# A change to a kernel

A Trainium2 kernel in Tile. Each change is traced through the code before it is run; then its result is given, and at the end why.

## The inputs

From the reference program:

~~~python
D_MODEL = 2048
BATCH = 1
SEQ = 256
DEPTH = 2
N_MEM = 256
EPS = 1e-6
SC_WIDTH = 1024
SC_KERNEL = 3
SSD_HEADS = 32
SSD_HEAD_DIM = 64
SSD_WIDTH = SSD_HEADS * SSD_HEAD_DIM
SSD_STATE = 128
SSD_GROUPS = 4
SSD_CONV = 4
SSD_CHUNK = 128
SSD_CONV_DIM = SSD_WIDTH + 2 * SSD_GROUPS * SSD_STATE
DT_MIN = 0.001
DT_MAX = 0.1
MLA_HEADS = 16
MLA_Q_RANK = 768
MLA_KV_RANK = 512
MLA_NOPE = 128
MLA_ROPE = 64
MLA_V = 128
MLA_WIDTH = MLA_HEADS * MLA_V
ROPE_THETA = 10000.0
Q_BLOCK = 128
MEM_HEADS = 4
MEM_HEAD_DIM = 128
MEM_WIDTH = MEM_HEADS * MEM_HEAD_DIM
EVEN_SPLITS = (SC_WIDTH, SC_WIDTH, SC_WIDTH, SC_WIDTH,
               SSD_WIDTH, SSD_CONV_DIM, SSD_HEADS, MEM_WIDTH, MEM_WIDTH)
EVEN_IN = sum(EVEN_SPLITS)
EVEN_OUT = SC_WIDTH + SSD_WIDTH + MEM_WIDTH
ODD_SPLITS = (MLA_Q_RANK, MLA_KV_RANK, MLA_ROPE, MLA_WIDTH, MEM_WIDTH, MEM_WIDTH)
ODD_IN = sum(ODD_SPLITS)
ODD_OUT = MLA_WIDTH + MEM_WIDTH
DEPTH_2 = 1
CHUNK = 64
N_MIXERS = 4
D_FF = 4 * D_MODEL
LRU_C = 8.0
def setup_inputs(seed=0):
    out = dict(first_inputs(seed))
    for name, value in second_inputs(seed + 1).items():
        if name != "x":
            out[name + "_2"] = value
    return out
def setup_inputs(seed=0):
    import zlib
    import numpy as np
    out = dict(_drawn_inputs(seed))
    spreads = {}
    factors = {'mem_norm_w': 8.0,
     'ssd_conv_b': 4.463,
     'norm1_w': 4.374,
     'mla_q_norm_w': 8.0,
     'mla_kv_norm_w': 6.811,
     'norm2_2': 3.304,
     'final_norm_2': 2.883,
     'ret_gn_gain_2': 5.112}
    for name, (base, spread) in spreads.items():
        noise = np.random.default_rng([zlib.crc32(name.encode()), seed]).standard_normal(out[name].shape)
        drawn = base * np.exp(spread * noise) if base else spread * noise
        out[name] = __import__('jax').numpy.asarray(drawn.astype(out[name].dtype))
    for name, factor in factors.items():
        out[name] = (out[name] * factor).astype(out[name].dtype)
    return out
~~~

## The kernel

This version passes the check below. Parts that the changes do not touch are left out, as marked.

~~~python
import numpy as np
import concourse.bass as bass
import concourse.tile as tile
from concourse import mybir
from concourse._compat import with_exitstack
F32 = mybir.dt.float32
F32R = mybir.dt.float32r
I32 = mybir.dt.int32
AF = mybir.ActivationFunctionType
ALU = mybir.AluOpType
AX = mybir.AxisListType
PSUM = bass.MemoryType.PSUM
D = 2048
T = 256
EPS = 1e-6
N_UNIT = 29
N_HALF = 13
N_SPLIT = 4
AHEAD = 2
MLP_PARTS = (6, 5, 5)
def rows(n, k0=0):
    return [(k0 + k, min(4, n - k)) for k in range(0, n, 4)]
def make_plan():
    plan = []
    def put(key, w, groups, c0, n=512, cols=None):
        plan.append((key, w, groups, np.arange(c0, c0 + n) if cols is None else cols))
    def put_a(key, w, c0):
        for i in range(2):
            put(key + (i,), w, [(0, 8), (8, 8)], c0 + i * 256, 256)
    k16 = rows(16)
    put(("mv", 0), "mem_v0", [(0, 1), (1, 1), (2, 2)] + rows(12, 4), 0)
    put_a(("mk", 0), "mem_k0", 0)
    put(("mv", 1), "mem_v1", k16, 0)
    put_a(("mk", 1), "mem_k1", 0)
    for i in range(3):
        put(("dtm", i), "w_in0", k16, 9216 + i * 352, 352)
    put_a(("B",), "w_in0", 8192)
    put_a(("C",), "w_in0", 8704)
    for g in range(4):
        put_a(("xs", g), "w_in0", 6144 + g * 512)
        put_a(("sz", g), "w_in0", 4096 + g * 512)
    for j in range(2):
        for what, c0 in (("c", 1024), ("v", 2048), ("z", 3072), ("b", 0)):
            put_a(("sc", what, j), "w_in0", c0 + j * 512)
    for cb in range(4):
        put(("out0", cb), "w_out0", rows(4, 24) + rows(16, 8) + rows(8), cb * 512)
    for j in range(2):
        put(("cq", j), "w_in1", k16, j * 384, 384)
    for j in range(2):
        put(("ck", j), "w_in1", k16, 768 + j * 288, 288)
    put_a(("mq",), "w_in1", 3392)
    put_a(("mz",), "w_in1", 3904)
    r = np.arange(128)
    for pr in range(8):
        b = pr * 384
        put(("uq", pr), "mla_w_uq", rows(6), 0,
            cols=np.concatenate([b + r, b + 192 + r, b + 128 + r[:64], b + 320 + r[:64]]))
        b = pr * 512
        put(("ukv", pr), "mla_w_ukv", rows(4), 0,
            cols=np.concatenate([b + r, b + 256 + r, b + 128 + r, b + 384 + r]))
        if pr % 2:
            put_a(("zc", pr // 2), "w_in1", 1344 + pr // 2 * 512)
    for cb in range(4):
        put(("out1", cb), "w_out1", [(16, 4)] + rows(16), cb * 512)
    def ret_pair(pr):
        put_a(("q", pr), "ret_w_in_2", pr * 512)
        put_a(("k", pr), "ret_w_in_2", 2048 + pr * 512)
        for h in (2 * pr, 2 * pr + 1):
            put(("v", h), "ret_w_in_2", k16, 4096 + h * 512)
            put(("g", h), "ret_w_in_2", k16, 8192 + h * 512)
    def ret_out(pr):
        for cb in range(4):
            put(("rout", pr, cb), "ret_w_out_2", rows(8, pr * 8), cb * 512)
    ret_pair(0)
    for pr in range(1, 4):
        ret_pair(pr)
        ret_out(pr - 1)
    ret_out(3)
    j0 = 0
    for i, n in enumerate(MLP_PARTS):
        for j in range(j0, j0 + n):
            put_a(("up", j), "mlp_w_up_2", j * 512)
        for cb in range(4):
            put(("down", i, cb), "mlp_w_down_2", rows(4 * n, 4 * j0), cb * 512)
        j0 += n
    return plan
PLAN = make_plan()
VECS = [("mem_norm_w", 16), ("norm0_w", 16), ("norm1_w", 16), ("final_norm_w", 16), ("norm1_2", 16),
        ("norm2_2", 16), ("ssd_norm_w", 16), ("mla_q_norm_w", 6), ("mla_kv_norm_w", 4),
        ("sc_conv_w", 24), ("ssd_conv_w", 96), ("ssd_conv_b", 24), ("ret_gn_gain_2", 32)]
NVEC = sum(n for _, n in VECS)
# ... lines 92 to 94 left out
    def __init__(self, ap):
        self.ap = ap
@with_exitstack
def block_kernel(ctx, tc, a, out):
    nc = tc.nc
    wraw = ctx.enter_context(tc.tile_pool(name="wraw", bufs=3))
    wsp = ctx.enter_context(tc.tile_pool(name="wsp", bufs=N_SPLIT))
    cst = ctx.enter_context(tc.tile_pool(name="cst", bufs=1))
    unit = ctx.enter_context(tc.tile_pool(name="unit", bufs=N_UNIT))
    half = ctx.enter_context(tc.tile_pool(name="half", bufs=N_HALF))
    tiny = ctx.enter_context(tc.tile_pool(name="tiny", bufs=24))
    psg = ctx.enter_context(tc.tile_pool(name="psg", bufs=2, space=PSUM))
    psb = ctx.enter_context(tc.tile_pool(name="psb", bufs=4, space=PSUM))
    serial = [0]
    free_banks = [4]
    def nm(s):
        serial[0] += 1
        return f"{s}_{serial[0]}"
    def U(shape, dt=F32, name="u"):
        return unit.tile(shape, dt, tag="u", name=nm(name))
    def H(shape, dt=F32, name="h"):
        return half.tile(shape, dt, tag="h", name=nm(name))
    def S(shape, name="s"):
        return tiny.tile(shape, F32, tag="t", name=nm(name))
    def C(shape, name, dt=F32):
        return cst.tile(shape, dt, name=name)
    def bank(shape, name):
        while free_banks[0] == 0:
            yield
        free_banks[0] -= 1
        return psb.tile(shape, F32, tag="b", name=nm(name))
    def rel():
        free_banks[0] += 1
    def wait(n):
        for _ in range(n):
            yield
    def tt(o, x, y, op):
        nc.vector.tensor_tensor(o, x, y, op)
    def ts(o, x, s1, s2, o1, o2=None):
        if s2 is None:
            nc.vector.tensor_scalar(o, x, s1, None, o1)
        else:
            nc.vector.tensor_scalar(o, x, s1, s2, o1, o2)
    def stt(o, x, s, y, o1, o2):
        nc.vector.scalar_tensor_tensor(o, x, s, y, o1, o2)
    def act(o, x, f, **kw):
        nc.scalar.activation(o, x, f, **kw)
    def mm(o, l, r, start, stop=True):
        nc.tensor.matmul(o, l, r, start=start, stop=stop, skip_group_check=True)
    def flat(ap):
        n = "abcd"[:ap.ndim - 1]
        return ap.rearrange(f"p {' '.join(n)} -> p ({' '.join(n)})")
    def split_to(hi, lo, x):
        nc.scalar.copy(hi, x)
        tt(lo, x, hi.bitcast(F32), ALU.subtract)
    sq = C([128, 3, 128], "sq")
    ident, tri, cmask = (sq[:, i, :] for i in range(3))
# ... lines 152 to 168 left out
    def col(name, i):
        return pv[:, voff[name] + i:voff[name] + i + 1]
# ... lines 171 to 179 left out
    class Feat:
        def __init__(self, name):
            self.name = name
            self.t = {}
            self.done = set()
        def alloc(self, u, nk=4):
            for k in range(0, nk, 2):
                self.t[u * 2 + k // 2] = U([128, 2, 2, 256], F32R, self.name)
        def hi(self, kt, n=1):
            t = self.t[kt // 2]
            return t[:, kt % 2, 0, :] if n == 1 else t[:, :, 0, :]
        def lo(self, kt, n=1):
            t = self.t[kt // 2]
            return t[:, kt % 2, 1, :] if n == 1 else t[:, :, 1, :]
        def both(self, kt):
            return self.t[kt // 2][:, kt % 2, :, :].rearrange("p a c -> p (a c)")
        def mark(self, u, k0=0, n=4):
            self.done.update(u * 4 + k for k in range(k0, k0 + n))
        def write(self, kt, src, n=1):
            split_to(self.hi(kt, n), self.lo(kt, n), src)
        def write_scaled(self, kt, n, src, w):
            for k in range(n):
                act(self.hi(kt + k), src(k), AF.Copy, scale=w(k))
            for k in range(n):
                stt(self.lo(kt + k), src(k), w(k), self.hi(kt + k).bitcast(F32), ALU.mult, ALU.subtract)
    def lay_a(nf):
        def f(ps):
            return [("A", ps[:, i, :], (i * 128, (i + 1) * 128), i, 0) for i in range(nf)]
        return f
    def lay_uq(ps):
        v = flat(ps)
        return [("A3", v[:, i * 256:(i + 1) * 256], (i * 128, (i + 1) * 128), i // 2, 0) for i in range(3)]
    def lay_b(ncols):
        def f(ps):
            return [("B", ps[:, t, 0:ncols], (0, ncols), t, t) for t in range(2)]
        return f
    def lay_ukv(ps):
        return ([("A3", ps[:, 0, h * 256:(h + 1) * 256], (h * 128, h * 128 + 128), 0, 0) for h in range(2)]
                + [("B", ps[:, 1, t * 256:(t + 1) * 256], (256, 512), 1, t) for t in range(2)])
    halves = {}
    def merged(post):
        def make(key, i):
            def f(ps):
                low = H([128, 2, 256], F32, "low")
                nc.scalar.copy(low, ps[:, :, 256:512])
                yield
                if key not in halves:
                    halves[key] = [U([128, 4, 256], F32, "blk"), 0]
                u = halves[key][0]
                tt(u[:, 2 * i:2 * i + 2, :], ps[:, :, 0:256], low, ALU.add)
                halves[key][1] += 1
                if halves[key][1] == 2:
                    halves.pop(key)
                    yield
                    yield from post(u)
            return f
        return make
    def add_job(entry, x, layout, post):
        key, w, groups, cols = entry
        job = Job()
        job.key, job.x, job.layout, job.post, job.ncols = key, x, layout, post, len(cols)
        job.ps, job.started = None, set()
        job.first = len(subs)
        for gi, (k0, nk) in enumerate(groups):
            off = woff.get(w, 0)
            n = 128 * nk * job.ncols
# ... lines 246 to 248 left out
            for s0 in range(0, nk, step):
                s = Job()
                s.job, s.gi, s.k0, s.nk, s.s0, s.src = job, gi, k0, nk, s0, src
                s.n = min(step, nk - s0)
                s.first = gi == 0 and s0 == 0
                s.last = gi == len(groups) - 1 and s0 + s.n >= nk
                subs.append(s)
        by_key[key] = job
    def emit_dma(m):
        s = subs[m]
        if m in pre_dma:
            pre_dma[m]()
        if s.s0 == 0:
            raw = wraw.tile([128, 2048], F32, tag="raw", name=nm("raw"))
            v = raw[:, 0:s.nk * s.job.ncols]
            (nc.scalar if m == 3 else nc.sync).dma_start(v, s.src)
            raws[(s.job.key, s.gi)] = v.rearrange("p (k c) -> p k c", c=s.job.ncols)
    def emit_split(m):
        s = subs[m]
        n, nc_ = s.n, s.job.ncols
        src = raws[(s.job.key, s.gi)][:, s.s0:s.s0 + n, :]
        hi = wsp.tile([128, 1024], F32R, tag="hi", name=nm("hi"))
        lo = wsp.tile([128, 1024], F32R, tag="lo", name=nm("lo"))
        hv_ = hi[:, 0:n * nc_].rearrange("p (k c) -> p k c", c=nc_)
        lv_ = lo[:, 0:n * nc_].rearrange("p (k c) -> p k c", c=nc_)
        split_to(hv_, lv_, src)
        splits[m] = (hv_, lv_)
    def emit_mm(m, only=None):
        s = subs[m]
        job = s.job
        if s.first and job.ps is None:
            job.ps = psg.tile([128, 2, 512], F32, tag="g", name=nm("g"))
        hv_, lv_ = splits[m]
        for k in range(s.n):
            kt = s.k0 + s.s0 + k
            xh, xl, xb = job.x.hi(kt), job.x.lo(kt), job.x.both(kt)
            for kind, dst, (c0, c1), bk, t in job.layout(job.ps):
                if only is not None and t != only:
                    continue
                wh, wl = hv_[:, k, c0:c1], lv_[:, k, c0:c1]
                if kind == "A":
                    trio = ((dst, wh, xb), (dst[:, 0:256], wl, xh))
                elif kind == "A3":
                    trio = ((dst, wh, xh), (dst, wh, xl), (dst, wl, xh))
                else:
                    sh, sl = xh[:, t * 128:t * 128 + 128], xl[:, t * 128:t * 128 + 128]
                    trio = ((dst, sh, wh), (dst, sh, wl), (dst, sl, wh))
                for d, l, r in trio:
                    mm(d, l, r, start=bk not in job.started, stop=False)
                    job.started.add(bk)
    def spawn(gen):
        tasks.append(gen)
    def step_tasks():
        for g in list(tasks):
            try:
                next(g)
            except StopIteration:
                tasks.remove(g)
    def run_stream():
        n = len(subs)
        at = {"dma": 0, "split": 0}
        def dma_to(limit):
            while at["dma"] < n and at["dma"] <= limit:
                emit_dma(at["dma"])
                at["dma"] += 1
        def drive(cond):
            guard = 0
            while not cond():
                step_tasks()
                guard += 1
                assert guard < 3000, "stuck"
        for m, s in enumerate(subs):
            if s.first and s.job.key in hooks:
                hooks[s.job.key]()
            while at["split"] < n and at["split"] <= m + (min(AHEAD, m) if m < n - 4 else 3):
                dma_to(at["split"])
                emit_split(at["split"])
                at["split"] += 1
            dma_to(min(at["split"] + 3, 2 * m + 2))
            drive(lambda: all(k in s.job.x.done for k in range(s.k0 + s.s0, s.k0 + s.s0 + s.n)))
            if m < n - 2:
                emit_mm(m)
                del splits[m]
                if s.last:
                    spawn(s.job.post(s.job.ps))
                step_tasks()
        for t in range(2):
            for m in (n - 2, n - 1):
                emit_mm(m, only=t)
            final_rows(subs[-1].job.ps, t)
        drive(lambda: not tasks)
    def evac_tr(feat, u, kp, ps, wcol):
        feat.write_scaled(u * 4 + kp, 2, lambda k: ps[:, k, :], lambda k: wcol(kp + k))
        feat.mark(u, kp, 2)
    def tr_block(src, feat, u, wcol, nk=4):
        feat.alloc(u, nk)
        held = []
        for kp in range(0, nk, 2):
            ps = yield from bank([128, 2, 256], "tr")
            for i in range(2):
                for t in range(2):
                    nc.tensor.transpose(ps[:, i, t * 128:(t + 1) * 128], src(t, kp + i), ident)
            held.append((kp, ps))
        yield
        for kp, ps in held:
            evac_tr(feat, u, kp, ps, wcol)
            rel()
    def tr_plain(dst, src):
        held = []
        for hp in range(2):
# ... lines 359 to 365 left out
        for hp in range(2):
            nc.scalar.copy(dst[:, hp * 2:hp * 2 + 2, :], held[hp])
            rel()
    def ssq(dst, src):
        junk = H(list(src.shape), F32, "junk")
        act(junk, src, AF.Square, accum_out=dst)
    def rstd_from(dst, sums, n, ncols):
        v = S([128, ncols])
        ts(v, sums, 1.0 / n, EPS, ALU.mult, ALU.add)
        nc.gpsimd.tensor_tensor(dst, v, mhalf[:, 0:ncols], ALU.pow)
    def token_stats(idx, cb, u):
        for t in range(2):
            ssq(part[:, idx, t, cb:cb + 1], u[:, t, :])
    def finish_stats(idx, slot, n, ncb=4):
        sm = S([128, 2])
        nc.vector.tensor_reduce(sm, part[:, idx, :, 0:ncb], AX.X, ALU.add)
        rstd_from(stat[:, slot, :], sm, n, 2)
    def bcast_rows(dst, rstd):
        ps = yield from bank([128, 256], "bc")
        for t in range(2):
            mm(ps[:, t * 128:(t + 1) * 128], rstd[:, t:t + 1].to_broadcast([128, 128]), ident, start=(t == 0))
        yield
        nc.scalar.copy(dst, ps)
        rel()
    def feat_rstd(dst, sqs, n):
        acc = sqs[0]
        for s in sqs[1:]:
            nc.gpsimd.tensor_tensor(acc, acc, s, ALU.add)
            yield
        nc.gpsimd.tensor_tensor(acc[:, 0:2, :], acc[:, 0:2, :], acc[:, 2:4, :], ALU.add)
        nc.gpsimd.tensor_tensor(acc[:, 0, :], acc[:, 0, :], acc[:, 1, :], ALU.add)
        yield
        yield
        ps = yield from bank([128, 2, 128], "fs")
        for t in range(2):
            mm(ps[:, t, :], acc[:, 0, t * 128:(t + 1) * 128], ones, start=(t == 0))
        yield
        rstd_from(dst, ps[:, :, 0], n, 2)
        rel()
        yield
    def three(dst, l, r, started, last=False):
        for i, (x, y) in enumerate(((l[0], r[0]), (l[0], r[1]), (l[1], r[0]))):
            mm(dst, x, y, start=(i == 0 and not started), stop=(last and i == 2))
    def parts(src, shape, name):
        hi, lo = U(shape, F32R, name + "h"), U(shape, F32R, name + "l")
        nc.scalar.copy(hi, src)
        yield
        tt(lo, src, hi.bitcast(F32), ALU.subtract)
        return hi, lo
    def mem_head(h, q, kT, v, mzs, feat, u, cnt):
        ps = yield from bank([128, 2, 256], "ma.s")
        for t in range(2):
            three(ps[:, t, :], [x[:, h, t * 128:(t + 1) * 128] for x in q], [x[:, h, :] for x in kT], t > 0, True)
        yield
        sc = 128 ** -0.5
        mx, nmx, sm, ri = S([128, 2]), S([128, 2]), S([128, 2]), S([128, 2])
        nc.vector.tensor_reduce(mx, ps, AX.X, ALU.max)
        ts(nmx, mx, -sc, None, ALU.mult)
        yield
        p = H([128, 2, 256], F32, "p")
        for t in range(2):
            act(p[:, t, :], ps[:, t, :], AF.Exp, bias=nmx[:, t:t + 1], scale=sc, accum_out=sm[:, t:t + 1])
        rel()
        yield
        nc.vector.reciprocal(ri, sm)
        for t in range(2):
            ts(p[:, t, :], p[:, t, :], ri[:, t:t + 1], None, ALU.mult)
        yield
        ps2 = yield from bank([128, 2, 256], "ma.t")
        for k in range(2):
            for t in range(2):
                nc.tensor.transpose(ps2[:, k, t * 128:(t + 1) * 128], p[:, t, k * 128:(k + 1) * 128], ident)
        yield
        ph, pl = H([128, 2, 256], F32R, "ph"), H([128, 2, 256], F32R, "pl")
        nc.scalar.copy(ph, ps2)
        yield
        tt(pl, ps2, ph.bitcast(F32), ALU.subtract)
        rel()
        yield
        ps3 = yield from bank([128, 256], "ma.o")
        for k in range(2):
            three(ps3, [x[:, k, h * 128:(h + 1) * 128] for x in v], (ph[:, k, :], pl[:, k, :]), k > 0, k == 1)
        yield
        y = H([128, 256], F32, "y")
        tt(y, ps3, mzs[:, h, :], ALU.mult)
        rel()
        yield
        feat.write(u * 4 + h, y)
        feat.mark(u, h, 1)
        cnt.append(h)
    def mem_attention(qT, kT, v, mzs, feat, u):
        feat.alloc(u)
        cnt = []
        qT = yield from parts(qT, [128, 4, 256], "mq")
        kT = yield from parts(kT, [128, 4, 256], "mk")
        v = yield from parts(v, [128, 2, 512], "mv")
        yield
        for h in range(4):
            spawn(mem_head(h, qT, kT, v, mzs, feat, u, cnt))
            yield from wait(4)
        while len(cnt) < 4:
            yield
    xres = {}
    memt, h0, y0, h1 = Feat("mem"), Feat("h0"), Feat("y0"), Feat("h1")
    cqT, ckT, y1, h2 = Feat("cq"), Feat("ck"), Feat("y1"), Feat("h2")
    yr, h3, hid = Feat("yr"), Feat("h3"), Feat("hid")
    memu, kv, L0, L1, RT = {}, {}, {}, {}, {}
    def load_t(src, u, name):
        t = U([128, 4, 256], F32, name)
        nc.sync.dma_start(flat(t), src[u])
        return t
    def start():
        nc.scalar.dma_start(pv, a["c_vec"])
        memu[0] = U([128, 4, 256], F32, "mem")
        def load_mem(u, lo, hi, eng=nc.sync):
            if u not in memu:
                memu[u] = U([128, 4, 256], F32, "mem")
            eng.dma_start(flat(memu[u])[:, lo:hi], a["mem"][u][:, lo:hi])
        pre_dma[0] = lambda: load_mem(0, 0, 256)
        pre_dma[1] = lambda: load_mem(0, 256, 512)
        pre_dma[2] = lambda: load_mem(0, 512, 1024)
        for u in range(1, 4):
            pre_dma[2 * u + 1] = lambda u=u: load_mem(u, 0, 1024, nc.scalar)
        nc.vector.memset(ones, 1.0)
# ... lines 490 to 493 left out
    def setup():
# ... lines 495 to 499 left out
        for i, n in enumerate(("ssd_dt_bias", "ssd_a_log", "ssd_d")):
            nc.scalar.dma_start(hv[:, i, :], a[n].partition_broadcast(128))
        yield from wait(4)
        nc.vector.tensor_copy(trs_r, trs)
        dv = hv[:, 2, :].rearrange("p (f two) -> p f two", two=2)
# ... lines 505 to 508 left out
    def prep_mem():
        sqs = []
        for u in range(4):
            memt.alloc(u)
            for kp, nk in ((0, 1), (1, 1), (2, 2)) if u == 0 else ((0, 2), (2, 2)):
                memt.write_scaled(u * 4 + kp, nk, lambda k: memu[u][:, kp + k, :],
                                  lambda k: col("mem_norm_w", u * 4 + kp + k))
                memt.mark(u, kp, nk)
                yield
            s = U([128, 4, 256], F32, "msq")
# ... lines 519 to 524 left out
    def prep_x():
        yield from wait(4)
        xu, sqs = [], []
        for u in range(4):
            xu.append(load_t(a["xt"], u, "xt"))
            yield from wait(2)
            s = U([128, 4, 256], F32, "xsq")
            act(s, xu[u], AF.Square)
# ... lines 533 to 538 left out
        for u in range(4):
            tt(xu[u], xu[u], rb0.unsqueeze(1).to_broadcast([128, 4, 256]), ALU.mult)
            yield
            h0.alloc(u)
            for kp in (0, 2):
                h0.write_scaled(u * 4 + kp, 2, lambda k: xu[u][:, kp + k, :],
                                lambda k: col("norm0_w", u * 4 + kp + k))
                yield
            h0.mark(u)
    def post_mv(i):
        def f(ps):
            u = U([128, 2, 512], F32, "v")
            nc.scalar.copy(u, ps)
            while "rbm" not in L0:
                yield
            for t in range(2):
                ts(u[:, t, :], u[:, t, :], stat[:, RM, t:t + 1], None, ALU.mult)
            kv["v", i] = u
            yield
        return f
    def post_mk(i):
        def f(ps):
            while "rbm" not in L0:
                yield
            kT = U([128, 4, 256], F32, "kT")
            tt(kT, ps, L0["rbm"].unsqueeze(1).to_broadcast([128, 4, 256]), ALU.mult)
            kv["k", i] = kT
            yield
        return f
    def rope_tables():
        tab = U([128, 3, 256], F32, "tab")
        L1["tab"] = tab
        posi = H([128, 256], I32, "posi")
        nc.sync.dma_start(posi, a["positions"][0].partition_broadcast(128))
        yield from wait(4)
        ang, kf, kh, r = (H([128, 256], F32, "rt") for _ in range(4))
        nc.vector.tensor_copy(ang, posi)
# ... lines 576 to 578 left out
        ts(kf, ang, float(np.float32(1.0 / (2 * np.pi))), None, ALU.mult)
        ts(kf, kf, big, None, ALU.add)
        ts(kf, kf, big, None, ALU.subtract)
        yield
        bigh = float(1.5 * 2 ** 35)
        ts(kh, kf, bigh, None, ALU.add)
        ts(kh, kh, bigh, None, ALU.subtract)
        tt(kf, kf, kh, ALU.subtract)
        yield
        rest = 2 * np.pi
        cur = ang
        for i in range(4):
            q = 2.0 ** (np.floor(np.log2(rest)) - 11)
            c = np.floor(rest / q) * q if i < 3 else rest
            rest = rest - c
            for turns in (kh, kf):
                stt(r, turns, -float(c), cur, ALU.mult, ALU.add)
                cur = r
            yield
        ts(r, r, float(np.float32(np.pi)), float(-np.float32(np.pi)), ALU.min, ALU.max)
        yield
        s = H([128, 256], F32, "rt")
        act(s, r, AF.Sin)
        act(kh, r, AF.Abs)
        yield
        ts(tab[:, 1, :], s, invf[:, 1:2], None, ALU.mult)
        ts(kh, kh, -1.0, float(np.float32(np.pi / 2)), ALU.mult, ALU.add)
        yield
        act(tab[:, 0, :], kh, AF.Sin)
        L1["rope"] = True
    dts = C([128, 2, 32], "dts")
    da = C([128, 2, 32], "da")
# ... lines 611 to 613 left out
    def post_dtm(i):
        def f(ps):
            if i == 0:
                L0["mq"] = U([128, 2, 512], F32, "mq")
                L0["mz"] = U([128, 2, 512], F32, "mz")
                raw = H([128, 2, 32], F32, "dtr")
                nc.vector.tensor_copy(raw, ps[:, :, 0:32])
                nc.scalar.copy(L0["mq"][:, :, 0:320], ps[:, :, 32:352])
                spawn(dt_task(raw))
                yield
            elif i == 1:
                nc.scalar.copy(L0["mq"][:, :, 320:512], ps[:, :, 0:192])
                act(L0["mz"][:, :, 0:160], ps[:, :, 192:352], AF.Silu)
                yield
                L0["qT"] = U([128, 4, 256], F32, "qT")
                yield from tr_plain(L0["qT"], L0.pop("mq"))
            else:
                act(L0["mz"][:, :, 160:512], ps[:, :, 0:352], AF.Silu)
                yield
                zT = U([128, 4, 256], F32, "zT")
                yield from tr_plain(zT, L0.pop("mz"))
                yield
                yield from mem_attention(L0.pop("qT"), kv.pop(("k", 0)), kv.pop(("v", 0)), zT, y0, 6)
        return f
    def dt_task(raw):
        z, u, w, m, d = (H([128, 2, 32], F32, "dt") for _ in range(5))
        for t in range(2):
            tt(z[:, t, :], raw[:, t, :], dtb, ALU.add)
        yield
        act(u, z, AF.Abs)
# ... lines 644 to 664 left out
        ps = yield from bank([128, 32], "sfx")
# ... lines 666 to 668 left out
        rel()
    def conv(src, dst, wname, bname, nw, K, f0):
        for f in range(4):
            full = col(wname, (K - 1) * nw + f0 + f)
            act(dst[:, f, :], src[:, f, :], AF.Identity, scale=full,
                bias=0.0 if bname is None else col(bname, f0 + f))
        yield
        for f in range(4):
            for s in range(1, K):
                stt(dst[:, f, s:], src[:, f, 0:256 - s], col(wname, (K - 1 - s) * nw + f0 + f), dst[:, f, s:],
                    ALU.mult, ALU.add)
            if f % 2:
                yield
    def post_conv(key, f0):
        def f(ps):
            u = U([128, 4, 256], F32, "xbc")
            yield from conv(ps, u, "ssd_conv_w", "ssd_conv_b", 24, 4, f0)
            act(u, u, AF.Silu)
            L0[key] = u
        return f
    def post_sz(g):
        def f(ps):
            act(ps, ps, AF.Silu)
            L0["sz", g] = ps
            yield
            yield from ssd_group(g)
        return f
# ... lines 696 to 698 left out
        for src in (dah, dal):
# ... lines 700 to 705 left out
        ps = yield from bank([128, 512], "seg")
# ... lines 707 to 715 left out
    def ssd_group(g):
        xs, sz, Bt, Ct = L0.pop(("xs", g)), L0.pop(("sz", g)), L0["B"], L0["C"]
        hs = slice(g * 8, g * 8 + 8)
        ps = yield from bank([128, 3, 128], "cb")
# ... lines 720 to 760 left out
        for hh in range(2):
# ... lines 762 to 779 left out
            for f in range(2):
                ff = hh * 2 + f
                stt(yf[:, ff, :], xs[:, ff, :], dcol[:, g * 4 + ff:g * 4 + ff + 1], pd[:, f, :], ALU.mult, ALU.add)
            rel()
        tt(yf[:, :, 128:256], yf[:, :, 128:256], toff, ALU.add)
        yield
        tt(yf, yf, sz, ALU.mult)
# ... lines 787 to 803 left out
    def post_sc(what, j):
        def f(u):
            if what == "c":
                L0["c"] = u
            elif what == "v":
                tt(u, u, L0.pop("c"), ALU.mult)
                yield
                cv = U([128, 4, 256], F32, "scv")
                yield from conv(u, cv, "sc_conv_w", None, 8, 3, j * 4)
                L0["cv"] = cv
            elif what == "z":
                act(u, u, AF.Silu)
                yield
                cv = L0.pop("cv")
                tt(cv, cv, u, ALU.mult)
                L0["cz"] = cv
            else:
                cz = L0.pop("cz")
                tt(cz, u, cz, ALU.mult)
                yield
                y0.alloc(j)
                for fp in (0, 2):
                    y0.write(j * 4 + fp, cz[:, fp:fp + 2, :], 2)
                y0.mark(j)
            yield
        return f
    def post_res(cb, idx, feat, wcol, fin):
        def f(ps):
            x = xres[cb]
            for t in range(2):
                tt(x[:, t, :], x[:, t, :], ps[:, t, :], ALU.add)
            yield
            yield from tr_block(lambda t, k: x[:, t, k * 128:(k + 1) * 128], feat, cb, wcol)
            token_stats(idx, cb, x)
            if cb == 3:
                yield
                fin()
        return f
    def load_x():
        for cb in range(4):
            xres[cb] = U([128, 2, 512], F32, "x")
            nc.sync.dma_start(
                xres[cb], a["x"][0, :, cb * 512:(cb + 1) * 512].rearrange("(t p) c -> p t c", p=128))
    ks = C([128, 3, 256], "ks", F32R)
    def fin1():
        finish_stats(2, R1, D)
        L1["r1"] = True
        def rest():
            yield
            yield from bcast_rows(L1["tab"][:, 2, :], stat[:, R1, :])
            L1["rb1"] = True
        spawn(rest())
    def post_cq(j):
        def f(ps):
            while "r1" not in L1:
                yield
            if j == 0:
                for t in range(2):
                    L1["cq", t] = U([128, 768], F32, "cq")
            for t in range(2):
                act(L1["cq", t][:, j * 384:(j + 1) * 384], ps[:, t, 0:384], AF.Copy, scale=stat[:, R1, t:t + 1])
            for t in range(2):
                ssq(part[:, 3, t, j:j + 1], L1["cq", t][:, j * 384:(j + 1) * 384])
            yield
            if j == 1:
                finish_stats(3, RQ, 768, 2)
                yield
                for t in range(2):
                    ts(L1["cq", t], L1["cq", t], stat[:, RQ, t:t + 1], None, ALU.mult)
                yield
                for u, nk in ((0, 4), (1, 2)):
                    yield from tr_block(
                        lambda t, k, u=u: L1["cq", t][:, (u * 4 + k) * 128:(u * 4 + k + 1) * 128],
                        cqT, u, lambda k, u=u: col("mla_q_norm_w", u * 4 + k), nk)
                for t in range(2):
                    L1.pop(("cq", t))
        return f
    def post_ck(j):
        def f(ps):
            if j == 0:
                for t in range(2):
                    L1["ck", t] = U([128, 576], F32, "ck")
            for t in range(2):
                act(L1["ck", t][:, j * 288:(j + 1) * 288], ps[:, t, 0:288], AF.Copy, scale=stat[:, R1, t:t + 1])
            w = 288 if j == 0 else 224
            for t in range(2):
                ssq(part[:, 4, t, j:j + 1], L1["ck", t][:, j * 288:j * 288 + w])
            yield
            if j == 1:
                ck = [L1.pop(("ck", t)) for t in range(2)]
                finish_stats(4, RK, 512, 2)
                kr = H([128, 2, 2, 64], F32, "kr")
                for t in range(2):
                    for d in range(2):
                        nc.gpsimd.tensor_copy(kr[:, t, d, :], ck[t][:, 512:576])
                yield
                for t in range(2):
                    ts(ck[t][:, 0:512], ck[t][:, 0:512], stat[:, RK, t:t + 1], None, ALU.mult)
                p2 = yield from bank([128, 256], "krT")
                for t in range(2):
                    nc.tensor.transpose(p2[:, t * 128:(t + 1) * 128], flat(kr[:, t, :, :]), ident)
                yield
                krT = H([128, 256], F32, "krT")
                nc.scalar.copy(krT, p2)
                rel()
                yield
                while "rope" not in L1:
                    yield
                yield from tr_block(lambda t, k: ck[t][:, k * 128:(k + 1) * 128], ckT, 0,
                                    lambda k: col("mla_kv_norm_w", k))
                tmp = H([128, 256], F32, "tmp")
                swap_mul(tmp, krT)
                tt(krT, krT, L1["tab"][:, 0, :], ALU.mult)
                tt(krT, krT, tmp, ALU.add)
                nc.scalar.copy(ks[:, 0, :], krT)
                yield
                for i in range(2):
                    d, z = slice(i * 64, i * 64 + 64), slice(64 - i * 64, 128 - i * 64)
                    tt(ks[d, 1 + i, :], krT[d, :], ks.bitcast(F32)[d, 0, :], ALU.subtract)
                    ts(ks[z, 1 + i, :], krT[z, :], 0.0, None, ALU.mult)
                L1["krope"] = True
        return f
    def post_z1(key, fn):
        def f(ps):
            while "rb1" not in L1:
                yield
            u = ps
            tt(u, u, L1["tab"][:, 2, :].unsqueeze(1).to_broadcast([128, 4, 256]), ALU.mult)
            yield
            if fn:
                act(u, u, AF.Silu)
            L1[key] = u
            if key == ("mz",):
                yield
                yield from mem_attention(L1.pop(("mq",)), kv.pop(("k", 1)), kv.pop(("v", 1)), L1.pop(("mz",)), y1, 4)
        return f
    def swap_mul(dst, src):
        for i in range(4):
            d, s = i * 32, (i ^ 1) * 32
            tt(dst[d:d + 32, :], src[s:s + 32, :], L1["tab"][s:s + 32, 1, :], ALU.mult)
    def post_uq(pr):
        def f(ps):
            v = flat(ps)
            vq = v[:, 0:512].rearrange("p (h c) -> p h c", c=256)
            q0 = H([128, 2, 128], F32, "q0")
            nc.scalar.copy(q0, vq[:, :, 0:128])
            q1 = H([128, 2, 2, 128], F32R, "q1")
            nc.scalar.copy(q1[:, 0, :, :], vq[:, :, 128:256])
            xr = H([128, 2, 256], F32, "xr")
            swap_mul(xr[:, 1, :], v[:, 512:768])
            tt(xr[:, 0, :], v[:, 512:768], L1["tab"][:, 0, :], ALU.mult)
            yield
            tt(q1[:, 1, :, :], vq[:, :, 128:256], q1.bitcast(F32)[:, 0, :, :], ALU.subtract)
            tt(xr[:, 0, :], xr[:, 0, :], xr[:, 1, :], ALU.add)
            qs = H([128, 2, 256], F32R, "qs")
            yield
            for d in range(2):
                m, o_ = slice(d * 64, d * 64 + 64), slice(64 - d * 64, 128 - d * 64)
                nc.scalar.copy(qs[m, d, :], xr[m, 0, :])
            yield
            for d in range(2):
                m, o_ = slice(d * 64, d * 64 + 64), slice(64 - d * 64, 128 - d * 64)
                tt(qs[o_, d, :], xr[m, 0, :], qs.bitcast(F32)[m, d, :], ALU.subtract)
            L1["q", pr] = (q0, q1, qs)
        return f
    def post_ukv(pr):
        def f(ps):
            vk = ps[:, 0, :].rearrange("p (h c) -> p h c", c=256)
            kk = U([128, 2, 2, 256], F32R, "kk")
            nc.scalar.copy(kk[:, 0, :, :], vk)
            vv = H([128, 2, 256], F32R, "vv")
            nc.scalar.copy(vv[:, 0, :], ps[:, 1, 0:256])
            k0, v1 = H([128, 2, 128], F32, "k0"), H([128, 256], F32, "v1")
            nc.scalar.copy(k0, vk[:, :, 0:128])
            nc.scalar.copy(v1, ps[:, 1, 256:512])
            yield
            tt(kk[:, 1, :, :], vk, kk.bitcast(F32)[:, 0, :, :], ALU.subtract)
            tt(vv[:, 1, :], ps[:, 1, 0:256], vv.bitcast(F32)[:, 0, :], ALU.subtract)
            while ("q", pr) not in L1 or "krope" not in L1:
                yield
            yield
            qs = L1.pop(("q", pr))
            spawn(attend(pr, 0, qs, kk, vv, k0, v1))
            yield from wait(3)
            spawn(attend(pr, 1, qs, kk, vv, k0, v1))
        return f
    def attend(pr, h, q, kk, vv, k0, v1):
        sc = 192 ** -0.5
        q0, q1, qs = q
        cols = ((0, 128), (256, 512))
        dst = ((0, 128), (128, 384))
        s = yield from bank([128, 512], "at.s")
        mm(s[:, 0:128], q0[:, h, :], k0[:, h, :], start=True)
        for t in range(2):
            for k_ in (ks[:, 0, :], ks[:, 1 + h, :]):
                mm(s[:, t * 256:(t + 1) * 256], qs[:, h, t * 128:(t + 1) * 128], k_, start=False)
        three(s[:, 256:512], (q1[:, 0, h, :], q1[:, 1, h, :]), (kk[:, 0, h, :], kk[:, 1, h, :]), True, True)
        yield
        for c0 in (0, 384):
            tt(s[:, c0:c0 + 128], s[:, c0:c0 + 128], cmask, ALU.add)
        mx, nmx, sm, ri = S([128, 2]), S([128, 2]), S([128, 2]), S([128, 2])
        for t, (c0, c1) in enumerate(cols):
            nc.vector.tensor_reduce(mx[:, t:t + 1], s[:, c0:c1], AX.X, ALU.max)
        ts(nmx, mx, -sc, None, ALU.mult)
        yield
        p = H([128, 384], F32, "p")
        for t in range(2):
            act(p[:, dst[t][0]:dst[t][1]], s[:, cols[t][0]:cols[t][1]], AF.Exp, bias=nmx[:, t:t + 1], scale=sc,
                accum_out=sm[:, t:t + 1])
        rel()
        yield
        nc.vector.reciprocal(ri, sm)
        for t, (c0, c1) in enumerate(dst):
            ts(p[:, c0:c1], p[:, c0:c1], ri[:, t:t + 1], None, ALU.mult)
        yield
        p2 = yield from bank([128, 384], "at.t")
        for i in range(3):
            nc.tensor.transpose(p2[:, i * 128:(i + 1) * 128], p[:, i * 128:(i + 1) * 128], ident)
        yield
        pT, p1 = H([128, 2, 256], F32R, "pT"), H([128, 128], F32, "p1")
        nc.scalar.copy(pT[:, 0, :], p2[:, 0:256])
        nc.scalar.copy(p1, p2[:, 256:384])
        yield
        tt(pT[:, 1, :], p2[:, 0:256], pT.bitcast(F32)[:, 0, :], ALU.subtract)
        rel()
        yield
        po = yield from bank([128, 256], "at.o")
        hc = slice(h * 128, (h + 1) * 128)
        three(po, (vv[:, 0, hc], vv[:, 1, hc]), (pT[:, 0, :], pT[:, 1, :]), False)
        mm(po[:, 128:256], v1[:, hc], p1, start=False)
        yield
        y = H([128, 256], F32, "y")
        nc.scalar.copy(y, po)
        rel()
        u, i = divmod(2 * pr + h, 4)
        while ("zc", u) not in L1:
            yield
        yield
        tt(y, y, L1["zc", u][:, i, :], ALU.mult)
        if 2 * u not in y1.t:
            y1.alloc(u)
        yield
        y1.write(u * 4 + i, y)
        y1.mark(u, i, 1)
    def fin2():
        finish_stats(5, RF, D)
        def scale_x():
            rot2 = H([128, 2, 256], F32, "rot")
            rb2 = H([128, 256], F32, "rb2")
            nc.sync.dma_start(flat(rot2), a["c_rot"])
            w = [U([128, 1024], F32, "fw") for _ in range(2)]
            for i in range(2):
                nc.sync.dma_start(w[i], a["final_norm_w"][i * 1024:(i + 1) * 1024].partition_broadcast(128))
            yield
            for cb in range(4):
                for t in range(2):
# ... lines 1060 to 1073 left out
    def post_qk(key, pr):
        def f(ps):
            while "rot" not in RT:
                yield
            rot2 = RT["rot"]
            u = U([128, 2, 2, 256], F32, key)
            v = ps.rearrange("p (h e) c -> p h e c", e=2)
            cs = rot2[:, 0, :].unsqueeze(1).to_broadcast([128, 2, 256])
            sn = rot2[:, 1, :].unsqueeze(1).to_broadcast([128, 2, 256])
            t1 = H([128, 2, 256], F32, "t1")
            tt(t1, v[:, :, 1, :], sn, ALU.mult)
            tt(u[:, :, 0, :], v[:, :, 0, :], cs, ALU.mult)
            tt(u[:, :, 0, :], u[:, :, 0, :], t1, ALU.subtract)
            yield
            tt(t1, v[:, :, 1, :], cs, ALU.mult)
            tt(u[:, :, 1, :], v[:, :, 0, :], sn, ALU.mult)
            tt(u[:, :, 1, :], u[:, :, 1, :], t1, ALU.add)
            RT[key, pr] = u
        return f
    def post_v(h):
        def f(ps):
            vh, vl = U([128, 2, 512], F32R, "vh"), U([128, 2, 512], F32R, "vl")
            for t in range(2):
                act(vh[:, t, :], ps[:, t, :], AF.Copy, scale=stat[:, R2, t:t + 1])
            yield
            for t in range(2):
                stt(vl[:, t, :], ps[:, t, :], stat[:, R2, t:t + 1], vh.bitcast(F32)[:, t, :],
                    ALU.mult, ALU.subtract)
            yield
            yield from ret_head(h, vh, vl)
        return f
    def post_g(h):
        def f(ps):
            u = U([128, 2, 512], F32, "g")
            for t in range(2):
                act(u[:, t, :], ps[:, t, :], AF.Silu, scale=stat[:, R2, t:t + 1])
            RT["g", h] = u
            yield
        return f
    def ret_head(h, vh, vl):
        mask = H([128, 384], F32, "mask")
        nc.sync.dma_start(mask, a["c_mask"][h])
        pr, i = divmod(h, 2)
# ... lines 1117 to 1120 left out
        ps = yield from bank([128, 384], "rs")
# ... lines 1122 to 1135 left out
        on = U([128, 2, 512], F32, "on")
        for t in range(2):
            po = yield from bank([128, 512], "ro")
            pieces = [(0, 0)] if t == 0 else [(128, 0), (256, 1)]
            n = 0
            for c, k_ in pieces:
# ... lines 1142 to 1144 left out
            yield
            st, mv, r, vv = S([128, 6]), S([128, 2]), S([128, 1]), S([128, 1])
            nc.vector.bn_stats(st, po)
            nc.vector.bn_aggr(mv, st)
            ts(vv, mv[:, 1:2], EPS, None, ALU.add)
            nc.gpsimd.tensor_tensor(r, vv, mhalf[:, 0:1], ALU.pow)
            yield
            ts(on[:, t, :], po, mv[:, 0:1], r[:, 0:1], ALU.subtract, ALU.mult)
            rel()
        while ("g", h) not in RT:
# ... lines 1155 to 1160 left out
    def post_add(cb):
        def f(ps):
            for t in range(2):
                tt(xres[cb][:, t, :], xres[cb][:, t, :], ps[:, t, :], ALU.add)
            yield
        return f
    r3sq = C([128, 2], "r3sq")
    fw2 = []
    def fin3():
        finish_stats(7, R3, D)
        def rest():
            yield
            tt(r3sq, stat[:, R3, :], stat[:, R3, :], ALU.mult)
            L1["r3"] = True
        spawn(rest())
    def post_up(j):
        def f(r):
            act(r, r, AF.Relu)
            yield
            tt(r, r, r, ALU.mult)
            yield
            hid.alloc(j)
            for kp in (0, 2):
                hid.write(j * 4 + kp, r[:, kp:kp + 2, :], 2)
            hid.mark(j)
        return f
    last_part = len(MLP_PARTS) - 1
    xw = {}
    def add_down(cb, ps, t):
        stt(xres[cb][:, t, :], ps[:, t, :], r3sq[:, t:t + 1], xres[cb][:, t, :], ALU.mult, ALU.add)
    def gain(cb, t):
        return fw2[cb // 2][:, (cb % 2) * 512:(cb % 2) * 512 + 512]
    def post_down(part_i, cb):
        def f(ps):
            for t in range(2):
                add_down(cb, ps, t)
            yield
            if part_i == last_part:
                token_stats(0, cb, xres[cb])
                yield
                for t in range(2):
                    xw[cb, t] = H([128, 512], F32, "xw")
                    tt(xw[cb, t], xres[cb][:, t, :], gain(cb, t), ALU.mult)
                yield
        return f
    def final_rows(ps, t):
        xw[3, t] = H([128, 512], F32, "xw")
        x3 = U([128, 512], F32, "x3")
        stt(x3, ps[:, t, :], r3sq[:, t:t + 1], xres[3][:, t, :], ALU.mult, ALU.add)
        junk = U([128, 512], F32, "junk")
        act(junk, x3, AF.Square, accum_out=part[:, 0, t, 3:4])
# ... lines 1212 to 1221 left out
    def load_fw2():
        for i in range(2):
            w = U([128, 1024], F32, "fw2")
            nc.sync.dma_start(w, a["final_norm_2"][i * 1024:(i + 1) * 1024].partition_broadcast(128))
            fw2.append(w)
    def vec4(name, cb):
        return lambda k: col(name, cb * 4 + k)
    makers = {}
    def add_a(entry, x, post):
        key = entry[0]
        if key[:-1] not in makers:
            makers[key[:-1]] = merged(post)
        add_job(entry, x, lay_a(2), makers[key[:-1]](key[:-1], key[-1]))
    for entry in PLAN:
        key = entry[0]
# ... lines 1237 to 1287 left out
_PLAIN = ["x", "positions", "ssd_dt_bias", "ssd_a_log", "ssd_d", "final_norm_w", "final_norm_2"]
# ... lines 1289 to 1311 left out
    for name, src in (("mem", "mem"), ("xt", "x")):
# ... lines 1313 to 1318 left out
        c0, n = int(cols[0]), len(cols)
        run = bool((np.diff(cols) == 1).all())
        for k0, nk in groups:
# ... lines 1322 to 1327 left out
def kernel(**inputs):
# ... lines 1329 to 1333 left out
    for name, v in lay_out(inputs).items():
        arrays[f"in_{name}_dram"] = v
        aps[name] = nc.dram_tensor(f"in_{name}_dram", v.shape, mybir.dt.from_np(v.dtype), kind="ExternalInput").ap()
    out = nc.dram_tensor("out_0_dram", (1, T, D), F32, kind="ExternalOutput").ap()
# ... lines 1338 to 1342 left out
~~~

## The check

Each version is built for the chip and then run in the instruction-level simulator with its race detector on. The run must end, and the outputs must be finite and agree with the reference within bounds. A version can fail by a data race, a semaphore race, a deadlock, NaN or inf, wrong values, a read of memory that it has not written, or a refusal by the build. The simulator fills memory that was never written with NaN and refuses most reads of bytes that still belong to an earlier tile. Tile gives a tile its slot at its first write; tiles of one tag take their slots in the order in which the code first writes them, while other ready work may be reordered; a deadlock over slots is found when the kernel is built.

## Change 1, to the kernel above

~~~diff
--- before.py
+++ after.py
@@ -24,8 +24,8 @@
     plan = []
     def put(key, w, groups, c0, n=512, cols=None):
         plan.append((key, w, groups, np.arange(c0, c0 + n) if cols is None else cols))
-    def put_a(key, w, c0):
-        for i in range(2):
+    def put_a(key, w, c0, which=(0, 1)):
+        for i in which:
             put(key + (i,), w, [(0, 8), (8, 8)], c0 + i * 256, 256)
     k16 = rows(16)
     put(("mv", 0), "mem_v0", [(0, 1), (1, 1), (2, 2)] + rows(12, 4), 0)
@@ -58,8 +58,7 @@
         b = pr * 512
         put(("ukv", pr), "mla_w_ukv", rows(4), 0,
             cols=np.concatenate([b + r, b + 256 + r, b + 128 + r, b + 384 + r]))
-        if pr % 2:
-            put_a(("zc", pr // 2), "w_in1", 1344 + pr // 2 * 512)
+        put_a(("zc", pr // 2), "w_in1", 1344 + pr // 2 * 512, (pr % 2,))
     for cb in range(4):
         put(("out1", cb), "w_out1", [(16, 4)] + rows(16), cb * 512)
     def ret_pair(pr):
@@ -324,7 +323,7 @@
                 dma_to(at["split"])
                 emit_split(at["split"])
                 at["split"] += 1
-            dma_to(min(at["split"] + 3, 2 * m + 2))
+            dma_to(min(at["split"] + 3, m + 3))
             drive(lambda: all(k in s.job.x.done for k in range(s.k0 + s.s0, s.k0 + s.s0 + s.n)))
             if m < n - 2:
                 emit_mm(m)
@@ -406,16 +405,20 @@
     def three(dst, l, r, started, last=False):
         for i, (x, y) in enumerate(((l[0], r[0]), (l[0], r[1]), (l[1], r[0]))):
             mm(dst, x, y, start=(i == 0 and not started), stop=(last and i == 2))
-    def parts(src, shape, name):
-        hi, lo = U(shape, F32R, name + "h"), U(shape, F32R, name + "l")
-        nc.scalar.copy(hi, src)
-        yield
-        tt(lo, src, hi.bitcast(F32), ALU.subtract)
-        return hi, lo
+    def parts(src, name):
+        w = H([128, 2, 256], F32R, name)
+        dst = [w[:, i, :] if src.ndim == 2 else w[:, i, :].rearrange("p (k c) -> p k c", c=128) for i in range(2)]
+        nc.scalar.copy(dst[0], src)
+        yield
+        tt(dst[1], src, dst[0].bitcast(F32), ALU.subtract)
+        return w[:, 0, :], w[:, 1, :]
     def mem_head(h, q, kT, v, mzs, feat, u, cnt):
+        qp = yield from parts(q[:, h, :], "mqp")
+        kp = yield from parts(kT[:, h, :], "mkp")
+        yield
         ps = yield from bank([128, 2, 256], "ma.s")
         for t in range(2):
-            three(ps[:, t, :], [x[:, h, t * 128:(t + 1) * 128] for x in q], [x[:, h, :] for x in kT], t > 0, True)
+            three(ps[:, t, :], [x[:, t * 128:(t + 1) * 128] for x in qp], kp, t > 0, True)
         yield
         sc = 128 ** -0.5
         mx, nmx, sm, ri = S([128, 2]), S([128, 2]), S([128, 2]), S([128, 2])
@@ -441,12 +444,13 @@
         yield
         tt(pl, ps2, ph.bitcast(F32), ALU.subtract)
         rel()
+        vp = yield from parts(v[:, :, h * 128:(h + 1) * 128], "mvp")
         yield
         ps3 = yield from bank([128, 256], "ma.o")
         for k in range(2):
-            three(ps3, [x[:, k, h * 128:(h + 1) * 128] for x in v], (ph[:, k, :], pl[:, k, :]), k > 0, k == 1)
-        yield
-        y = H([128, 256], F32, "y")
+            three(ps3, [x[:, k * 128:(k + 1) * 128] for x in vp], (ph[:, k, :], pl[:, k, :]), k > 0, k == 1)
+        yield
+        y = p[:, 0, :]
         tt(y, ps3, mzs[:, h, :], ALU.mult)
         rel()
         yield
@@ -456,13 +460,9 @@
     def mem_attention(qT, kT, v, mzs, feat, u):
         feat.alloc(u)
         cnt = []
-        qT = yield from parts(qT, [128, 4, 256], "mq")
-        kT = yield from parts(kT, [128, 4, 256], "mk")
-        v = yield from parts(v, [128, 2, 512], "mv")
-        yield
         for h in range(4):
             spawn(mem_head(h, qT, kT, v, mzs, feat, u, cnt))
-            yield from wait(4)
+            yield from wait(7)
         while len(cnt) < 4:
             yield
     xres = {}
@@ -973,7 +973,8 @@
             nc.scalar.copy(kk[:, 0, :, :], vk)
             vv = H([128, 2, 256], F32R, "vv")
             nc.scalar.copy(vv[:, 0, :], ps[:, 1, 0:256])
-            k0, v1 = H([128, 2, 128], F32, "k0"), H([128, 256], F32, "v1")
+            kv1 = H([128, 2, 256], F32, "kv1")
+            k0, v1 = kv1[:, 0, :].rearrange("p (h c) -> p h c", c=128), kv1[:, 1, :]
             nc.scalar.copy(k0, vk[:, :, 0:128])
             nc.scalar.copy(v1, ps[:, 1, 256:512])
             yield
@@ -1020,7 +1021,7 @@
         for i in range(3):
             nc.tensor.transpose(p2[:, i * 128:(i + 1) * 128], p[:, i * 128:(i + 1) * 128], ident)
         yield
-        pT, p1 = H([128, 2, 256], F32R, "pT"), H([128, 128], F32, "p1")
+        pT, p1, y = H([128, 2, 256], F32R, "pT"), p[:, 0:128], p[:, 128:384]
         nc.scalar.copy(pT[:, 0, :], p2[:, 0:256])
         nc.scalar.copy(p1, p2[:, 256:384])
         yield
@@ -1032,7 +1033,6 @@
         three(po, (vv[:, 0, hc], vv[:, 1, hc]), (pT[:, 0, :], pT[:, 1, :]), False)
         mm(po[:, 128:256], v1[:, hc], p1, start=False)
         yield
-        y = H([128, 256], F32, "y")
         nc.scalar.copy(y, po)
         rel()
         u, i = divmod(2 * pr + h, 4)
~~~

### Trace

**1. The diff, in order.**
- `put_a` gains `which`, and `zc` halves are spread one per `pr` (PLAN order, DRAM layout, `halves`).
- The DMA prefetch limit becomes `m + 3` (tag `raw`, `pre_dma`).
- `parts` writes one H tile `[128, 2, 256]` F32R per operand instead of two U tiles.
- `mem_head` splits q, k and v itself, and `y` becomes `p[:, 0, :]`.
- `mem_attention` drops its splits and uses `wait(7)`.
- `post_ukv` packs `k0` and `v1` into `kv1`.
- `attend` puts `p1` and `y` inside `p`.

**2. `zc` halves.** For pr=0 `which` is `(0,)`, giving key `("zc",0,0)` at column 1344. For pr=1 it is `(1,)`, giving `("zc",0,1)` at 1600. pr=7 gives `("zc",3,1)` at 1344+1536+256=3136, which ends at 3392, where `mq` starts. Could the halves be merged wrongly? `halves[key]` is keyed by `("zc",u)`, `makers` caches one per `key[:-1]`, and `i` picks `u[:, 2*i:2*i+2, :]`. `post` runs only at count 2, so no half is read unwritten. The dispatch at lines 1237–1287 is left out; every printed rule uses the key alone.

**3. Prefetch.** m=0: split 0 is emitted, `at["split"]`=1, limit min(4,3)=3 (formerly 2). m=1: limit 4. m=2: split reaches 5, limit 5. m=4: limit 7. Can `prep_mem` meet a missing `memu[u]`? `pre_dma[3]`, `[5]` and `[7]` are now met at m=0, 2 and 4. The drive stops once sub m's k tiles are marked, so `prep_mem` takes about one step per trip: three for u=0 and two for each later u. It reaches u=1 around m=2, u=2 around m=4, u=3 around m=6. Each load precedes its reader, though part of `prep_mem` is left out.

DMA 3 is the fourth `raw` tile with three slots. It needs raw 0, whose readers (split 0) are emitted earlier at m=0. It sits on the scalar queue behind that split's `nc.scalar.copy`, so nothing circular forms. Later, `dma_to(at["split"])` still precedes every `emit_split`, so `raws` is always filled.

**4. `parts` shapes.** `q[:, h, :]` has ndim 2, so `dst` is `w[:, 0, :]` and `w[:, 1, :]`, each 256 wide. `v[:, :, h*128:(h+1)*128]` is `[128,2,128]`, so `dst` is viewed as (k c). Then `x[:, k*128:(k+1)*128]` is exactly the former `x[:, k, h cols]`. Both halves are written (copy, then subtract) before the matmuls, and operands stay F32R. `kp` is a (hi, lo) pair, as `three` expects. In the printed lines only `mem_head` calls `parts`; whether a left-out line keeps the old signature cannot be seen.

**5. `y = p[:, 0, :]`.** Does the product overwrite live probabilities? The last reads of `p` are the transposes into `ps2`. The path `ps2` → `ph`/`pl` → `ps3` → `tt(y, ps3, ...)` already orders the write after them, and Tile tracks the write-after-read on the tile. `feat.write` then reads `y` fully written.

**6. `attend` aliases.** `p` is 384 wide: `p1` is columns 0–127, `y` columns 128–383, disjoint. `nc.scalar.copy(p1, p2[:, 256:384])` follows all three transposes that read `p`; it reads their output and Tile orders the write after the reads. `y` is written from `po`, whose matmul reads `p1`, in other columns. `p1` keeps F32, matching `v1`. `kv1`: plane 0 viewed as (h c) receives `vk[:, :, 0:128]`, plane 1 `ps[:, 1, 256:512]`; `k0[:, h, :]` and `v1[:, hc]` read written bytes.

**7. H slots, 13.** One head, by step: `qp` at 1, `kp` at 2, matmul at 4, `p` at 6, `ph` at 9, `pl` and `vp` at 10, `ps3` at 12, end at 14. Heads start 7 apart, so two overlap, with at most 4+2=6 live. For pr, assuming the left-out split step is 1024 // ncols: 3 uq, 2 ukv and 4 zc subs make a period of 9. Tiles `q0,q1,xr` appear at 2, `qs,vv,kv1` at 4, `p` of head 0 at 9, head 1's `p` and `pT` of head 0 at 12. Two pairs overlapping give 5+6=11, so 17 with the heads: over 13 in program order.

Does that deadlock? A full pool locks only if every holder needs an H tile first written later; other ready work may run. `qp`/`kp` need only their matmul once both exist; `q0,q1,qs` need only score matmuls once `kv1` exists. True blockers are about `p,ph,pl` (3), `vv,kv1` and two `p` (4), and `q0,q1,xr` (3): 10, below 13. A `low` tile drains after one add.

**8. y waiting on `zc`.** For pr=0, `p` now holds `y` until pr=1's half arrives around trip 17, and that half needs one `low`. Blockers then are pr=0's two `p`, pr=1's `vv,kv1` and the head's 3: seven. `low` gets a slot. Banks are not held here, since `rel()` precedes the `zc` loop.

**9. U slots, 29.** Six split tiles vanish; q, k, v stay until the last head. Layer 1 near pr=3: h1 8, xres 4, tab 1, cq 3, ck 2, mem inputs 4, y1 4, `zc` 1, `kk` 2, giving 29. Near pr=7: 18+8+1+2=29. `kk` frees after score matmuls without needing a U tile, and h1 frees before the last `y1.alloc`. It fits, tightly.

**10. Layer 0.** Mem attention lasts about 40 steps instead of about 31, so its tail meets `ssd_group(0)`, whose H use is left out. Only three head tiles can block there, and the dt tiles should be finished by then.

**11. Weighing.** No wrong byte, unwritten read or unordered access was found. The only open danger is a slot cycle (D) through left-out H users or a bank-and-slot chain. The riskiest new access is `y` over `p` in `mem_head`, closed by the transposes that feed `ps2` and then `ps3`. The forecast is a pass.

Verdict before the run: it passes the check (chance of passing: 74 in 100).

### Result

The version deadlocked.

~~~text
DeadlockException: Deadlock detected!
Tile raw_1354_8231 (needed by I-8232, InstDMACopy from kernel.py::263) is waiting for a slot of tag 'raw' of pool 'wraw' (bufs=3); all of that tag's slots are held by raw_1319_8026, raw_1332_8115, raw_1345_8188.
Tile kv1_1323_8066 (needed by I-8067, InstTensorCopy from kernel.py::978) is waiting for a slot of tag 'h' of pool 'half' (bufs=13); all of that tag's slots are held by kv1_1261_7725, mvp_1320_8053, p_1289_7879, p_1290_7882, p_1314_8013, ph_1311_8007, pl_1312_8008, q0_1305_7968, q1_1306_7970, qs_1316_8021, vv_1260_7723, vv_1322_8064, xr_1307_7972.
If the tiles on a line above must be live at the same time, raise bufs= for their tag or give some of them another tag.
  line 1338, in kernel: with _tile.TileContext(nc) as tc:
~~~

## Trying a fix

The message shows `kv1_1323` lacking an H slot: 13 are held. Pair before: `kv1_1261`, `vv_1260`, two `p`. Current pair: `q0_1305`, `q1_1306`, `xr_1307`, `qs_1316`, `vv_1322`. Memory head: the third `p`, `ph_1311`, `pl_1312`, `mvp_1320`; 4+5+4, and `kv1` is fourteenth. The `nc.scalar.copy(k0, ...)` that wants it likely holds up the later Scalar work, including weight splits, so Vector never finishes `xr` or the second plane of `mvp`, and `raw` fills behind it. The change set this off by splitting v while `y = p[:, 0, :]` keeps a dead `p` alive. A repair must hold fewer tiles there. Letting `p` go after its transposes frees one; `q0`, half a tile, can take the plane of `xr` left dead by the rotary sum, freeing another without more SBUF.

~~~diff
--- before.py
+++ after.py
@@ -451,5 +451,5 @@
             three(ps3, [x[:, k * 128:(k + 1) * 128] for x in vp], (ph[:, k, :], pl[:, k, :]), k > 0, k == 1)
         yield
-        y = p[:, 0, :]
+        y = H([128, 256], F32, "y")
         tt(y, ps3, mzs[:, h, :], ALU.mult)
         rel()
@@ -946,6 +946,4 @@
             v = flat(ps)
             vq = v[:, 0:512].rearrange("p (h c) -> p h c", c=256)
-            q0 = H([128, 2, 128], F32, "q0")
-            nc.scalar.copy(q0, vq[:, :, 0:128])
             q1 = H([128, 2, 2, 128], F32R, "q1")
             nc.scalar.copy(q1[:, 0, :, :], vq[:, :, 128:256])
@@ -956,4 +954,6 @@
             tt(q1[:, 1, :, :], vq[:, :, 128:256], q1.bitcast(F32)[:, 0, :, :], ALU.subtract)
             tt(xr[:, 0, :], xr[:, 0, :], xr[:, 1, :], ALU.add)
+            q0 = xr[:, 1, :].rearrange("p (h c) -> p h c", c=128)
+            nc.scalar.copy(q0, vq[:, :, 0:128])
             qs = H([128, 2, 256], F32R, "qs")
             yield
~~~

At the reported point 12 H tiles are live instead of 14. The new `y` comes after the `ps3` matmuls, which free `ph`, `pl` and `mvp`. `q0` is written after the add that last reads its plane, and the rotary query reads only plane 0, so the values stay. Later phases of the heads against the pairs reach about 13 by hand count, and the U pool is tight at 29; a later slot cycle is the main risk. Chance of passing: 66 in 100.

The patched version passed the check.

The run confirms that the reported slot cycle is gone and that no later one appears. It does not show which hunk was needed, since neither ran alone, and the patched version was not run on a chip. The patch cures the fault. It gives up `y` inside `p` in `mem_head`, and the copy into `q0` now waits for the add in `xr`. The message lists no `mqp` or `mkp` tile and only one `mvp`, so a single memory head held slots there. The memory head's `p` is `p_1289` or `p_1290`, because `mem_head` asks for `p` before `ph_1311`; `p_1314` belongs to the attention pair. The count of 4+5+4 stands.

## Why change 1 failed

What decides the case is that each live tile holds one slot of its tag, that slots go out in order of first write, and that here the holders' last uses likely stand behind the Scalar copy into `k0` that waits for its slot. The slot rule comes from the stated behaviour of Tile. Before the change, the split v of the memory heads lay in U tiles, and `y` was an H tile first written after `p` was dead, so neither added to tag `h` at the first write of `k0`.

On a chip. The build stops while the instructions are being ordered, so no program exists and nothing reaches a chip.

The trace in hindsight. Step 7 went wrong. It reached the right danger, counted 17 against 13 in program order, and then dismissed it: "10, below 13". That sum leaves out three tiles that its own timeline names: `vp` beside `p`, `ph` and `pl`; `qs` beside `q0`, `q1` and `xr`; and the new pair's `vv`, written just before `kv1`. With them the pool is full before `kv1` is placed.

The step left `qs` out of its blockers and said that `q0,q1,qs` "need only score matmuls once `kv1` exists", yet `kv1` was the tile to be placed, so all three are blockers. It also assumed without checking that holders with no further `h` tile to write could always finish. Listing what `post_uq`, `post_ukv`, `attend` and `mem_head` hold at the first write of `kv1` would have shown the full pool. The patched version shortens one of those lists by the dead `p` and another by `q0`.

Step 8's "seven" starts from a moment when the next pair's `kv1` already has its slot, and it leaves out the split of v as well, so it settles nothing about this one. Step 10's "three head tiles" makes the same omission. Step 11 repeated the danger as open but still forecast a pass.

To carry over. When a change moves tiles into a shared tag or makes one tile serve two lives, list every live tile of that tag at each first write, count those that need the tile being placed as blockers, and check whether the other holders' releases come after it in the code.
